# A change to a kernel

A Trainium2 kernel in raw Bass. Each change is traced through the code before it is run; then its result is given, and at the end why.

## The inputs

From the reference program:

~~~python
D_MODEL = 1024
BATCH = 1
SEQ = 256
DEPTH = 2
HEAD_DIM = 64
NA_HEADS = 8
DIFF_HEADS = 4
GQA_Q_HEADS = 8
GQA_KV_HEADS = 2
BRANCH_WIDTH = 512
N_BRANCHES = 3
D_FF = 2816
GRID_W = 64
NA_WIN_ROWS = 8
NA_WIN_COLS = 16
WINDOW = 128
BLOCK = 128
T5_BUCKETS = 32
T5_MAX_DIST = 128
T5_HEADS = DIFF_HEADS + GQA_Q_HEADS
NEG_INF = -1e30
EPS = 1e-6
PROJ_SPLITS = (
    NA_HEADS * HEAD_DIM, NA_HEADS * HEAD_DIM, NA_HEADS * HEAD_DIM,
    DIFF_HEADS * 2 * HEAD_DIM, DIFF_HEADS * 2 * HEAD_DIM, DIFF_HEADS * 2 * HEAD_DIM,
    GQA_Q_HEADS * HEAD_DIM, GQA_KV_HEADS * HEAD_DIM, GQA_KV_HEADS * HEAD_DIM,
)
W_IN_COLS = sum(PROJ_SPLITS)
PROJ_OFFSETS = tuple(sum(PROJ_SPLITS[:i + 1]) for i in range(len(PROJ_SPLITS) - 1))
CHUNK = 64
N_MEM = 256
N_A_LAYERS = DEPTH // 2
N_B_LAYERS = DEPTH - N_A_LAYERS
MAIN_WIDTH = 3 * D_MODEL // 4
MEM_WIDTH = D_MODEL // 4
MIX_WIDTH = MAIN_WIDTH + MEM_WIDTH
HG_HEAD_DIM = 128
HG_HEADS = MAIN_WIDTH // HG_HEAD_DIM
MEM_HEADS = 4
def setup_inputs(seed=0):
    out = dict(first_inputs(seed))
    for name, value in second_inputs(seed + 1).items():
        if name != "x":
            out[name + "_2"] = value
    return out
def setup_inputs(seed=0):
    import zlib
    import numpy as np
    out = dict(_drawn_inputs(seed))
    spreads = {}
    factors = {'b_gate': 8.0,
     'na_rpb': 3.627,
     'diff_subln_g': 3.693,
     'gqa_sink': 8.0,
     'ffn1_norm_2': 4.724,
     'mix_norm_2': 3.891,
     'mem_norm_2': 8.0,
     'mem_q_gain_2': 8.0,
     'mem_k_gain_2': 8.0,
     'hgrn_o_gain_2': 5.566,
     'fox_q_gain_2': 25.037,
     'kv_norm_2': 8.0,
     'fox_f_bias_2': 5.952,
     'fox_k_gain_2': 21.96,
     'ffn2_norm_2': 5.561}
    for name, (base, spread) in spreads.items():
        noise = np.random.default_rng([zlib.crc32(name.encode()), seed]).standard_normal(out[name].shape)
        drawn = base * np.exp(spread * noise) if base else spread * noise
        out[name] = __import__('jax').numpy.asarray(drawn.astype(out[name].dtype))
    for name, factor in factors.items():
        out[name] = (out[name] * factor).astype(out[name].dtype)
    return out
~~~

## The kernel

This version passes the check below. Parts that the changes do not touch are left out, as marked.

~~~python
import math
from contextlib import ExitStack
import numpy as np
import concourse.bass as bass
from concourse import mybir
F32 = mybir.dt.float32
F32R = mybir.dt.float32r
ALU = mybir.AluOpType
ACT = mybir.ActivationFunctionType
AX_X = mybir.AxisListType.X
P = 128
D_MODEL = 1024
SEQ = 256
DEPTH = 2
D_FF = 2816
KT = D_MODEL // P
FT = D_FF // P
TT = SEQ // P
HD = 64
# ... lines 20 to 27 left out
C_ID, C_BLK, C_PRE, C_ONE, C_NAM, C_SEG, C_LEFT, C_HM, C_CAUS, C_HOT, C_GM, C_END = np.cumsum(
    [0, P, P, P, P, GRID_W, 7 * P, P, 7 * HD, TT * SEQ, 512, 512]).tolist()
R_NORM, R_FINAL, R_FFN1, R_MIX, R_MEM, R_KV, R_FFN2 = 0, 48, 56, 72, 88, 104, 112
# ... lines 31 to 76 left out
        self.fill = [0] * 8
# ... lines 78 to 91 left out
def mixed_transformer(nc, A, C, out):
# ... lines 93 to 162 left out
    with ExitStack() as ctx:
        def sb(name, shape, dt=F32):
            return ctx.enter_context(nc.sbuf_tensor(name, shape, dt))
        def sem(name):
            return ctx.enter_context(nc.semaphore(name))
        ring_base = (nc.sbuf_base + 31) // 32 * 32
        sb("weights", [P, RING * SLOT + 8])
# ... lines 170 to 172 left out
        xT = sb("xT", [P, KT, SEQ])
# ... lines 174 to 177 left out
        accT = sb("accT", [P, 2, 2, SEQ])
        cst = sb("cst", [P, C_SEG])
        rows = sb("rows", [P, 2, P])
        cols = sb("cols", [P, 2, P])
        epsc = sb("epsc", [P, 1])
        memk = sb("memk", [P, DEPTH, 2, SEQ])
# ... lines 184 to 196 left out
        hll = nc.alloc_sbuf_tensor_at("hll", [P, 2, TT, P], F32R, offset=qn_base)
# ... lines 198 to 201 left out
        def at(name, off, shape, dt=F32):
            n = 4
            for s in shape[1:]:
                n *= s
            assert off + n <= ARENA - 32, (name, off + n)
            return nc.alloc_sbuf_tensor_at(name, shape, dt, offset=base + off)
        K = 1024
        natl = at("natl", 0, [P, 2, TT, D_MODEL])
        hot = at("hot", 16 * K, [P, 1024])
# ... lines 211 to 217 stand in the diff
        rstdm = at("rstdm", 74 * K, [P, SEQ])
        ssq = at("ssq", 81 * K, [P, 4])
        sqw = at("sqw", 56 * K, [P, 2, SEQ])
        rstdf = at("rstdf", 58 * K, [P, SEQ])
        onat = at("onat", 0, [P, TT, D_MODEL])
        act = at("act", 0, [P, FT, 2 * SEQ], F32R)
# ... lines 224 to 230 left out
        mrg = at("mrg", 59 * K, [P, KT, 2 * SEQ], F32R)
# ... lines 232 to 265 left out
        ps = ctx.enter_context(nc.psum_tensor("ps", [P, 8, 512], F32))
        ident, blk, pre, one = (cst[:, c:c + P] for c in (C_ID, C_BLK, C_PRE, C_ONE))
        gain = lambda tile, row: cols[:, tile, row:row + 1]
        raw_in = [sem(f"raw_in{i}") for i in range(RING)]
        hi_done, lo_done = sem("hi_done"), sem("lo_done")
        slot_done = sem("slot_done")
        acc_copied = sem("acc_copied")
        summed = sem("summed")
        acc_free = sem("acc_free")
        z_post = sem("z_post")
        gate_done = sem("gate_done")
        x_ready = sem("x_ready")
        sq_ready, sum_done, rstd_ready = sem("sq_ready"), sem("sum_done"), sem("rstd_ready")
        final_rstd = sem("final_rstd")
        h_hi, h_lo = sem("h_hi"), sem("h_lo")
# ... lines 281 to 284 left out
        filled = [sem(f"filled{i}") for i in range(8)]
        drained = [sem(f"drained{i}") for i in range(8)]
# ... lines 287 to 289 left out
        f_gate, lf_done = sem("f_gate"), sem("lf_done")
        hx_ready, hs_ready = sem("hx_ready"), sem("hs_ready")
        ho_sq, ho_rs, ho_n = sem("ho_sq"), sem("ho_rs"), sem("ho_n")
        hl_hi, seg_ready = sem("hl_hi"), sem("seg_ready")
        hs_half, hn_rs, hn_mul, hg_mul = sem("hs_half"), sem("hn_rs"), sem("hn_mul"), sem("hg_mul")
# ... lines 295 to 301 stand in the diff
        rows_turned, cols_in = sem("rows_turned"), sem("cols_in")
        ssq_done, diag_ready = sem("ssq_done"), sem("diag_ready")
        mk_sq, mk_rs = sem("mk_sq"), sem("mk_rs")
        small_exp = sem("small_exp")
        nat_turned, t5_done = sem("nat_turned"), sem("t5_done")
        lb_ready, fz_ready, fz_log, fl_ready = sem("lb_ready"), sem("fz_ready"), sem("fz_log"), sem("fl_ready")
        gate_out, gate_in = sem("gate_out"), sem("gate_in")
        o_ready, out_sem = sem("o_ready"), sem("out_sem")
        dve_link = sem("dve_link")
        block = ctx.enter_context(nc.Block())
        vecs = [(0, R_NORM, 0, A["norm_g"].rearrange("l j (k p) -> (l j k) p", p=P)),
# ... lines 313 to 319 stand in the diff
                (1, R_LB, 0, A["hgrn_lb_logits_2"].rearrange("l (k p) -> (l k) p", p=P)),
                (1, R_HG, 0, A["hgrn_o_gain_2"]),
                (1, R_SUB, 0, A["diff_subln_g"]),
                (1, R_FB, 116, A["fox_f_bias_2"].rearrange("(a n) -> a n", a=1))]
        for c in (0, HD):
            vecs += [(1, R_MQ, c, A["mem_q_gain_2"]), (1, R_MK, c, A["mem_k_gain_2"]), (1, R_FQ, c, A["fox_q_gain_2"]),
                     (1, R_FK, c, A["fox_k_gain_2"].rearrange("(a n) -> a n", a=1))]
        N_VEC = sum(v[0] for v in vecs) + 3
        def slot_sources(kind, arg, s):
            if kind == "start":
                return k_tiles(A["w_mem_kv_2"][s // 2])[:, :, SEQ * (s % 2):SEQ * (s % 2) + SEQ]
            if kind == "mix":
                w, s = (A["w_in"], s) if s < 15 else (A["w_gate"], s - 15)
# ... lines 333 to 344 left out
            if kind == "fox":
                c = SEQ * (6, 0, 1, 2, 3, 4, 5)[s]
                return k_tiles(A["w_in_b_2"][0])[:, :, c:c + SEQ]
# ... lines 348 to 354 left out
        @block.sync
        def _(sp):
            n = Place()
            def load(g, r, src):
                if not isinstance(g, int) or g >= RING:
# ... lines 360 to 367 stand in the diff
                if kind == "ffn":
                    w_gate, w_up, w_down = ffn_w[arg[0]]
                    def pair(i, j):
                        for m, w in enumerate((w_gate, w_up)):
                            load(n.g + 2 * i + m, (n.g + 2 * j + m) % RING, k_tiles(w)[:, :, bass.ds(i * SEQ, SEQ)])
                    ring_loop(sp, FT // 2, pair)
                    for s in range(FT // 2):
                        g = n.g + FT + s
                        load(g, g % RING, slot_sources("down", w_down, s))
# ... lines 377 to 385 stand in the diff
                sp.wait_ge(o_ready, 2 * t + 2)
                sp.dma_start(out[0].rearrange("(t p) d -> p t d", p=P)[:, t, :], onat[:, t, :]).then_inc(out_sem, 16)
            sp.wait_ge(out_sem, 16 * TT)
        @block.gpsimd
        def _(pool):
            n = Place()
            nc.gpsimd.memset(rows[:, :, :], 0.0).then_inc(zeroed, 1)
# ... lines 393 to 395 left out
            for tile, row, c, src in vecs:
                if tile == 1:
                    k, m = src.shape
                    pool.dma_start(rows[row:row + k, tile, c:c + m], src).then_inc(vec_in, 16)
            pool.dma_start(relb[:, :], A["rel_bias_table"]).then_inc(vec_in, 16)
            lam = A["diff_lambda"]
            pool.dma_start(lamp[:, :, :, :], bass.AP(lam.tensor, 0, [[0, P], [4 * HD, DEPTH], [HD, 4], [1, HD]])).then_inc(vec_in, 16)
            pool.dma_start(sinkc[:, :, :], bass.AP(A["gqa_sink"].tensor, 0, [[0, P], [8, DEPTH], [1, 8]])).then_inc(vec_in, 16)
            for l in range(DEPTH):
                pool.dma_start(rpbp[0:120, l, 48:79], A["na_rpb"][l].rearrange("h r c -> (h r) c")).then_inc(small_in, 16)
# ... lines 406 to 408 left out
            pool.dma_start(rpb_tab.rearrange("l r c -> r l c"), rpbp[0:120, :, :]).then_inc(tab_out, 16)
            pool.wait_ge(t5_done, 1)
            pool.dma_start(t5_tab, t5s[0:12, :]).then_inc(tab_out, 16)
            pool.wait_ge(tab_out, 32)
# ... lines 413 to 415 left out
            for kind, *arg in PLAN:
# ... lines 417 to 443 left out
                elif (kind, *arg[:1]) == ("ffn", 3):
                    pool.wait_ge(slot_done, n.g)
                    pool.dma_start(hcst[:, :], C[:, C_SEG:C_CAUS]).then_inc(hcst_in, 16)
                elif (kind, *arg[:1]) == ("ffn", 5):
                    pool.wait_ge(slot_done, n.g)
                    pool.dma_start(caus[:, :, :], C[:, C_CAUS:C_HOT].rearrange("p (a n) -> p a n", a=TT)).then_inc(hcst_in, 16)
                elif (kind, *arg[:1]) == ("ffn", 6):
# ... lines 451 to 453 left out
                    pool.dma_start(fb[:, 1], bass.AP(gate_tab.tensor, 0, [[0, P], [SEQ, 12], [1, SEQ]])).then_inc(gate_in, 16)
                n.g += SLOTS.get(kind, 0)
        @block.tensor
        def _(pe):
            n = Place()
            mm = nc.tensor.matmul
            def fill(b):
                if n.fill[b]:
                    pe.wait_ge(drained[b], n.fill[b])
                n.use(b)
            stats_due = []
            def statistics():
# ... lines 466 to 469 left out
                if what == "both":
                    mm(ps[:, 4, 0:SEQ], one, sqw[:, 0, :], start=True, stop=True)
                    mm(ps[:, 4, SEQ:], one, sq[:, 0, :], start=True, stop=True).then_inc(filled[4], 1)
# ... lines 473 to 478 left out
            def weights(g):
                pe.wait_ge(lo_done, g + 1)
            def acc_bank(e):
                if not isinstance(e, int) or e >= 2:
                    pe.wait_ge(summed, e - 1)
            def upper(dst, r, col, rhs, first):
                mm(dst, whi[:, r, col:col + P], rhs, start=first, stop=False, skip_group_check=True)
            def lower(dst, r, col, rhs, last):
                return mm(dst[:, 0:SEQ], wlo[:, r, col:col + P], rhs[:, 0:SEQ], start=False, stop=last, skip_group_check=True)
# ... lines 488 to 509 left out
            def token_slot(g, e, bank, src, hooks=None, waits=None):
                weights(g)
                acc_bank(e)
                for k in range(KT):
                    if waits:
                        waits(k)
                    w_hi, w_lo = (w[:, g % RING, k * SEQ:(k + 1) * SEQ] for w in (whi, wlo))
                    for t in range(TT):
                        dst = ps[:, bank, t * SEQ:(t + 1) * SEQ]
                        hi, lo = (src[:, k, b + t * P:b + (t + 1) * P] for b in (0, SEQ))
                        mm(dst, hi, w_hi, start=k == 0 and t == 0, stop=False, skip_group_check=True)
                        mm(dst, hi, w_lo, start=False, stop=False, skip_group_check=True)
                        last = mm(dst, lo, w_hi, start=False, stop=k == KT - 1, skip_group_check=True)
                    if hooks and k in hooks:
                        hooks[k]()
                last.then_inc(slot_done, 1)
# ... lines 526 to 533 left out
            def narrow_duo(g, rhs, waits, first):
# ... lines 535 to 541 left out
                for k in range(first, KT):
                    waits(k)
                    last = narrow((k,), g, 0, rhs)
                last.then_inc(slot_done, 1)
                narrow(range(4, KT), g + 1, 1, rhs).then_inc(slot_done, 1)
            def slot(g, gr, e, er, rhs, nts=(0, 1), hooks=None, waits=None):
                weights(g)
                acc_bank(e)
                for k in range(KT):
                    if waits:
                        waits(k)
                    last = part((k,), gr, er, rhs, nts)
                    if hooks and k in hooks:
                        hooks[k]()
                last.then_inc(slot_done, 1)
                if waits and stats_due:
                    statistics()
            def duo(g, e, rhs, waits, first, second=4, order=tuple(range(KT))):
# ... lines 560 to 562 left out
                for k in order[:first]:
                    waits(k)
# ... lines 565 to 570 left out
                for k in order[first:]:
                    waits(k)
                    last = part((k,), g, e, rhs, ends=ends)
                last.then_inc(slot_done, 1)
                part(order[second:], g + 1, e + 1, rhs, ends=ends).then_inc(slot_done, 1)
            def h_in(k):
                if k % 2 == 0:
                    pe.wait_ge(h_lo, 4 * (n.h - 1) + k // 2 + 1)
# ... lines 579 to 585 left out
            def qk_norm(src=qn, b=7):
# ... lines 587 to 589 left out
                mm(ps[:, b, :], blk, src[:, :, :].rearrange("p a n -> p (a n)"), start=True, stop=True).then_inc(filled[b], 1)
            def unit_steps(units, L, PT, queries, keys, values, ready):
# ... lines 592 to 621 left out
                def turn(u, c):
                    if 0 <= u < len(units) and not (c and units[u][0] == "diff"):
# ... lines 624 to 627 left out
                        for t in range(TT):
                            for a in range(TT):
                                last = nc.tensor.transpose(ps[:, b, t * SEQ + (1 - a) * P:t * SEQ + (2 - a) * P],
                                                           L[:, u % 2, c, a, t * P:(t + 1) * P], ident)
                        last.then_inc(filled[b], 1)
                        turned.setdefault(u, []).append((b, n.fill[b]))
                return mid, end, value_fill
            for kind, *arg in PLAN:
                if kind == "start":
                    def turn_in(i, j):
                        for k in (2 * j, 2 * j + 1):
                            for t in range(TT):
# ... lines 640 to 679 stand in the diff
                    n.h += 1
                elif kind == "ffn":
                    duo(n.g, n.e, h, h_in, 6)
                    if n.f == 0:
                        pe.wait_ge(mk_sq, 1)
                        for l, b in enumerate((7, 5)):
                            fill(b)
                            mm(ps[:, b, :], blk, qm[:, l].rearrange("p a n -> p (a n)"), start=True, stop=True).then_inc(filled[b], 1)
# ... lines 688 to 703 left out
                    for s in range(FT // 2):
                        weights(n.g + s)
                        r = (n.g + s) % RING
                        if s == 0:
                            for m in range(2):
                                pe.wait_ge(summed, n.e - 1 + m)
# ... lines 710 to 745 left out
                        last.then_inc(slot_done, 1)
# ... lines 747 to 749 left out
                elif kind == "mix":
                    e0 = n.e
                    def ready(k):
                        unit = MIX_UNITS[k][0]
                        pe.wait_ge(acc_free, e0 + {"na": 4, "diff": 10, "gqa": 15}[unit])
# ... lines 755 to 757 left out
                    for s in range(27):
                        step = MIX_STEPS.index(s) if s in MIX_STEPS else None
                        def between():
                            if s - 1 in V_SLOTS:
                                pe.wait_ge(acc_free, e0 + s)
# ... lines 763 to 804 left out
                elif kind == "out":
                    rhs, waits = (mrg, mrg, yh, yf)[arg[0]], h_in
                    if arg[0] == 2:
                        def waits(k):
# ... lines 809 to 858 left out
                elif kind == "hgrn":
                    e0 = n.e
                    turn_fill = {}
                    def head(what, hh, t):
# ... lines 863 to 910 left out
                        else:
                            root = hroot if hh == 1 else sq[:, 6:8, :]
# ... lines 913 to 931 left out
                    for s in range(2, 13):
                        if s == 2:
                            qk_norm()
                        hooks = {2 * p + 1: (lambda p=p: turn_at(s, p)) for p in range(3)}
# ... lines 936 to 956 left out
                elif kind == "fox":
                    q0 = n.q
# ... lines 959 to 1002 left out
                    for s in range(2, 7):
# ... lines 1004 to 1013 left out
                        hooks = {1: lambda: scores(i), 2: lambda: values(i - 2), 3: third,
                                 5: lambda: scores(i + 1), 6: lambda: values(i - 1)}
                        if s == 2:
                            hooks = {2: third, 3: lambda: qk_norm(sq[:, 6:8, :])}
# ... lines 1018 to 1032 left out
        def _(act_e):
            n = Place()
            fn = nc.scalar.activation
            guard = [None, None]
            def load_log():
                nc.scalar.preload_act_table_set("natural_log")
            def split(g, gr):
                if isinstance(g, int) and g >= TOTAL:
                    return
                act_e.wait_ge(raw_in[gr % RING], 4 * g + (16 - 4 * (gr % RING)))
                if not isinstance(g, int) or g >= RING:
                    act_e.wait_ge(slot_done, g - (RING - 1))
                fn(whi[:, gr % RING, :], raw[:, gr % RING, :], ACT.Copy).then_inc(hi_done, 1)
            stats_due = []
            def mean_log():
                n.use(4)
                act_e.wait_ge(filled[4], n.fill[4])
                if stats_due and stats_due[0] == "both":
                    fn(rstd[:, 0:SEQ], ps[:, 4, 0:SEQ], ACT.Ln, bias=gain(1, R_EPS), scale=1.0 / D_MODEL)
                    fn(rstdf[:, :], ps[:, 4, SEQ:], ACT.Ln, bias=epsc[:, 0:1], scale=1.0 / D_MODEL).then_inc(drained[4], 1)
                else:
                    m = SEQ + 2 if stats_due and stats_due[0] == "values" else SEQ
                    fn(rstd[:, 0:m], ps[:, 4, 0:m], ACT.Ln, bias=epsc[:, 0:1], scale=1.0 / D_MODEL).then_inc(drained[4], 1)
            def mean_root():
# ... lines 1057 to 1059 left out
                fn(rstd[:, 0:m], rstd[:, 0:m], ACT.Exp, scale=-0.5).then_inc(rstd_ready, 1)
                if what == "both":
                    fn(rstdf[:, :], rstdf[:, :], ACT.Exp, scale=-0.5).then_inc(final_rstd, 1)
            def norm_pair(j, row, x=None, src=xT, dst=h):
                act_e.wait_ge(x_ready, (n.x if x is None else x) + j + 1)
                for k in (2 * j, 2 * j + 1):
                    last = fn(dst[:, k, 0:SEQ], src[:, k, :], ACT.Copy, scale=gain(0, row + k))
                last.then_inc(h_hi, 1)
            def squares(j, x=None):
                act_e.wait_ge(x_ready, (n.x if x is None else x) + j + 1)
                fn(sq[:, 2 * j:2 * j + 2, :], xT[:, 2 * j:2 * j + 2, :], ACT.Square).then_inc(sq_ready, 1)
            def copy_out(g, c, e, er, only=None):
                if stats_due:
                    mean_log()
                if guard[c % 2]:
                    act_e.wait_ge(*guard[c % 2])
                act_e.wait_ge(slot_done, g + 1)
                b = 2 * (er % 2)
                if only is not None:
                    fn(accT[:, c % 2, only, :], ps[:, b + only, SEQ:], ACT.Copy).then_inc(acc_copied, 1)
                else:
                    fn(accT[:, c % 2, :, :], ps[:, b:b + 2, SEQ:], ACT.Copy).then_inc(acc_copied, 1)
                if stats_due:
                    mean_root()
            def token_out(g, bank, dst, scales):
                act_e.wait_ge(slot_done, g + 1)
                for t in range(TT):
                    last = fn(dst[:, t, :], ps[:, bank, t * SEQ:(t + 1) * SEQ], ACT.Copy, scale=scales[:, t:t + 1])
                last.then_inc(acc_copied, 1)
            def rsqrt(dst, srcs, width, drains, done):
                load_log()
                for b, (d, src) in zip(drains, srcs):
                    act_e.wait_ge(filled[b], n.fill[b])
                    fn(d, src, ACT.Ln, bias=epsc[:, 0:1], scale=1.0 / width).then_inc(drained[b], 1)
                for b in drains:
                    act_e.wait_ge(drained[b], n.fill[b])
                fn(dst, dst, ACT.Exp, scale=-0.5).then_inc(done, 1)
# ... lines 1097 to 1109 left out
            def rows_out(dst, src, b=6, scale=1.0):
                n.use(b)
                act_e.wait_ge(filled[b], n.fill[b])
                fn(dst, src, ACT.Copy, scale=scale).then_inc(drained[b], 1)
            def unit_steps(units, L, PT, y, ytile):
# ... lines 1115 to 1142 left out
                def end(k):
                    turned(k - 1, 0)
                    if 0 <= k - 2 < len(units):
                        u = k - 2
                        b = unit_banks(units[u][0], u)[2]
                        act_e.wait_ge(filled[b], n.use(b))
                        if units[u][0] == "diff":
                            fn(sq[:, u, :], ps[:, b, 0:SEQ], ACT.Copy).then_inc(drained[b], 1)
                        else:
# ... lines 1152 to 1157 stand in the diff
                    k, m = src.shape
# ... lines 1159 to 1192 stand in the diff
                    n.use(3)
                    n.use(5)
                    n.use(6)
                    split(5, 5)
                    token_out(3, 2, memv[:, 1], ssq)
                    guard[1] = (acc_free, 4)
                    fn(qm[:, 0], memk[:, 0], ACT.Square)
                    act_e.wait_ge(acc_free, 3)
                    fn(qm[:, 1], memk[:, 1], ACT.Square).then_inc(mk_sq, 1)
# ... lines 1202 to 1208 stand in the diff
                    stats_due.append(arg[0] if arg else "one")
                elif kind == "norm":
                    act_e.wait_ge(slot_done, n.g)
                    for j in range(4):
                        norm_pair(j, arg[0], n.x - 4)
                    n.h += 1
                elif kind == "normed":
                    n.h += 1
                elif kind == "ffn":
                    q0 = FT // 2 * n.f
                    for w in guard:
                        if w:
                            act_e.wait_ge(*w)
# ... lines 1222 to 1229 stand in the diff
                        fn(accT[:, c % 2], accT[:, c % 2], ACT.Silu).then_inc(silu_done, 1)
                        if not isinstance(i, int) or i or q0:
                            act_e.wait_ge(act_lo, q0 + i)
                        copy_out(g + 1, c + 1, e + 1, er + 1)
                        split(g + 2 + AHEAD, gr + 2 + AHEAD)
                        act_e.wait_ge(prod_ready, q0 + i + 1)
                        fn(act[:, bass.ds(2 * i, 2), 0:SEQ], accT[:, (c + 1) % 2], ACT.Copy).then_inc(act_hi, 1)
                        if not isinstance(i, int) or i < FT // 2 - 1:
                            copy_out(g + 2, c, e + 2, er)
                            split(g + 3 + AHEAD, gr + 3 + AHEAD)
# ... lines 1240 to 1245 stand in the diff
                        for l, b in enumerate((7, 5)):
                            n.use(b)
                            act_e.wait_ge(filled[b], n.fill[b])
                            fn(qm[:, l].rearrange("p a n -> p (a n)"), ps[:, b, :], ACT.Ln, bias=epsc[:, 0:1], scale=1.0 / HD)\
                                .then_inc(drained[b], 1)
                        for b in (7, 5):
                            act_e.wait_ge(drained[b], n.fill[b])
                        fn(qm[:, :], qm[:, :], ACT.Exp, scale=-0.5).then_inc(mk_rs, 1)
# ... lines 1254 to 1257 left out
                    if arg[0] == 6:
# ... lines 1259 to 1261 left out
                        fn(fz[:, 1, :], fz[:, 1, :], ACT.Exp, scale=-1.0).then_inc(fz_log, 1)
                        act_e.wait_ge(fz_log, 2)
                        load_log()
                        fn(fz[:, 1, :], fz[:, 1, :], ACT.Ln, bias=one[:, 0:1]).then_inc(fz_log, 1)
                        roots = ((sq[:, 6:8, :], 7), (qn, 5))
                        for d, b in roots:
                            act_e.wait_ge(filled[b], n.use(b))
                            fn(d[:, :, :].rearrange("p a n -> p (a n)"), ps[:, b, :], ACT.Ln, bias=epsc[:, 0:1],
                               scale=1.0 / HD).then_inc(drained[b], 1)
                        for d, b in roots:
                            act_e.wait_ge(drained[b], n.fill[b])
                            fn(d[:, :, :], d[:, :, :], ACT.Exp, scale=-0.5).then_inc(qn_rs, 1)
# ... lines 1274 to 1294 left out
                elif kind == "mix":
                    l = arg[0]
                    mid, end = unit_steps(MIX_UNITS, Lmix, PTmix, ymix, lambda k: k)
                    def gate(s):
                        if s >= 15:
                            t = accT[:, (n.c + s) % 2]
                            act_e.wait_ge(acc_free, n.e + s + 1)
# ... lines 1302 to 1307 left out
                    for s in range(27):
# ... lines 1309 to 1316 left out
                        if s in TOKEN_SLOTS:
                            v = TOKEN_SLOTS[s] * P
                            act_e.wait_ge(rstd_ready, n.n)
# ... lines 1320 to 1330 left out
                elif kind == "branch":
                    Lw = Lmix[:, 0].rearrange("p c a n -> p (c a n)")
                    for s in range(6):
# ... lines 1334 to 1340 left out
                        if s == 2:
                            act_e.wait_ge(ho_n, n.o)
                            fn(ymix[:, 4:8, 0:SEQ], sq[:, 4:8, :], ACT.Copy).then_inc(y_hi, 1)
# ... lines 1344 to 1375 left out
                elif kind == "hgrn":
                    def head(what, hh, t):
# ... lines 1378 to 1391 left out
                        elif what == "sums":
# ... lines 1393 to 1395 left out
                            root = hroot if hh // 2 == 1 else sq[:, 6:8, :]
# ... lines 1397 to 1400 left out
                        else:
                            root = hroot if hh == 1 else sq[:, 6:8, :]
# ... lines 1403 to 1421 left out
                    for s in range(13):
# ... lines 1423 to 1449 left out
                        if s == 1:
# ... lines 1451 to 1453 left out
                            fn(qn[:, :, :].rearrange("p a n -> p (a n)"), ps[:, b, :], ACT.Ln, bias=epsc[:, 0:1],
                               scale=1.0 / HD).then_inc(drained[b], 1)
# ... lines 1456 to 1491 left out
                elif kind == "fox":
# ... lines 1493 to 1533 left out
                    for s in range(7):
# ... lines 1535 to 1542 left out
                        elif s == 2:
                            load_log()
                            for d, b in ((qn, 3), (sq[:, 6:8, :], 7)):
                                act_e.wait_ge(filled[b], n.use(b))
                                fn(d[:, :, :].rearrange("p a n -> p (a n)"), ps[:, b, :], ACT.Ln, bias=epsc[:, 0:1],
                                   scale=1.0 / HD).then_inc(drained[b], 1)
# ... lines 1549 to 1580 left out
        def _(dve):
# ... lines 1582 to 1587 left out
            def split(g, gr):
                if isinstance(g, int) and g >= TOTAL:
                    return
                dve.wait_ge(hi_done, g + 1)
                v.tensor_tensor(wlo[:, gr % RING, :], raw[:, gr % RING, :], whi[:, gr % RING, :].bitcast(F32), ALU.subtract)\
                    .then_inc(lo_done, 1)
            def acc(er):
                return ps[:, 2 * (er % 2):2 * (er % 2) + 2, 0:SEQ]
            def add_up(dst, c, e, er, cr=None, scaled=True, root=None):
                dve.wait_ge(acc_copied, c + 1)
                v.tensor_tensor(dst, acc(er), accT[:, (c if cr is None else cr) % 2], ALU.add).then_inc(summed, 1)
                dve.wait_ge(summed, e + 1)
                if not scaled:
                    return
                if root is None:
                    dve.wait_ge(rstd_ready, n.n)
                v.tensor_tensor(dst, dst, rstd2 if root is None else root, ALU.mult).then_inc(acc_free, 1)
            def token_taken(c, e):
                dve.wait_ge(acc_copied, c + 1)
                dve.wait_ge(summed, e)
                v.memset(tick[:, 0:1], 0.0).then_inc(summed, 1)
                dve.wait_ge(acc_free, e)
                v.memset(tick[:, 1:2], 0.0).then_inc(acc_free, 1)
            rstd2 = bass.AP(rstd[:, :].tensor, rstd[:, :].offset, [rstd[:, :].ap[0], [0, 2], [1, SEQ]])
            def norm_pair(j, row, src=xT, dst=h):
                dve.wait_ge(h_hi, 4 * n.h + j + 1)
                for k in (2 * j, 2 * j + 1):
                    last = v.scalar_tensor_tensor(dst[:, k, SEQ:], src[:, k, :], gain(0, row + k), dst[:, k, 0:SEQ].bitcast(F32),
                                                  ALU.mult, ALU.subtract)
                last.then_inc(h_lo, 1)
# ... lines 1618 to 1642 left out
            def unit_steps(units, L, y, ytile, layer=0):
                turned, logits_fill = {}, {}
                def mid(k):
                    if 0 <= k - 3 < len(units) and units[k - 3][0] not in ("diff", "mem"):
                        lower_part(k - 3)
                    if k < len(units):
                        kind, j, _ = units[k]
                        banks = unit_banks(kind, k)[0]
                        for c, b in enumerate(banks):
# ... lines 1652 to 1677 left out
                            if kind == "gqa":
# ... lines 1679 to 1682 left out
                                v.tensor_scalar(esnk[:, k % 2, c, :], m, sink, None, ALU.subtract).then_inc(l_ready, 1)
# ... lines 1684 to 1724 left out
            def small_vectors():
# ... lines 1726 to 1740 left out
                link(v.memset(cols[:, 1, R_EPS:R_EPS + 1], EPS * EPS))
                lb = cols[:, 1, R_LB:R_LB + 6]
                v.tensor_tensor(lbc[:, 0, :], lb, lb, ALU.subtract).then_inc(lb_ready, 1)
                dve.wait_ge(mk_rs, 1)
                for l in range(DEPTH):
                    v.scalar_tensor_tensor(memk[:, l], memk[:, l], gain(1, R_MK + l), qm[:, l], ALU.mult, ALU.mult)
# ... lines 1747 to 1749 left out
                link(v.tensor_tensor(lbc[:, 2, :], lbc[:, 1, :], lbc[:, 1, :], ALU.subtract))
                link(v.tensor_scalar(lbc[:, 3, :], lbc[:, 2, :], -1.0, 1.0, ALU.mult, ALU.add))
                for l in range(DEPTH):
                    lam_init = 0.8 - 0.6 * math.exp(-0.3 * l)
                    link(v.tensor_tensor(lamw[:, l, 4:5], lamw[:, l, 3:4], lamw[:, l, 2:3], ALU.subtract))
# ... lines 1755 to 1797 stand in the diff
                    n.use(5)
                    dve.wait_ge(filled[5], 1)
                    v.scalar_tensor_tensor(t5s[0:12, :], ps[0:12, 5, :], 1.0 / SCALE, hot[0:12, 512:1024],
# ... lines 1801 to 1817 stand in the diff
                elif kind == "norm":
                    for j in range(4):
                        norm_pair(j, arg[0])
                    n.h += 1
                elif kind == "normed":
                    n.h += 1
                elif kind == "ffn":
                    q0 = FT // 2 * n.f
                    b0, b1 = accT[:, n.c % 2], accT[:, (n.c + 1) % 2]
                    def gate_sums(i):
                        add_up(b0, n.c + 2 * i, n.e + 2 * i, n.e, n.c)
                    def pair(i, j):
                        g, gr = n.g + 2 * i, n.g + 2 * j
                        add_up(b1, n.c + 2 * i + 1, n.e + 2 * i + 1, n.e + 1, n.c + 1)
                        dve.wait_ge(acc_free, n.e + 2 * i + 2)
                        dve.wait_ge(silu_done, q0 + i + 1)
                        v.tensor_tensor(b1, b0, b1, ALU.mult).then_inc(prod_ready, 1)
                        split(g + 2 + AHEAD, gr + 2 + AHEAD)
                        dve.wait_ge(act_hi, q0 + i + 1)
                        a_t = act[:, bass.ds(2 * i, 2), :]
                        v.tensor_tensor(a_t[:, :, SEQ:], b1, a_t[:, :, 0:SEQ].bitcast(F32), ALU.subtract).then_inc(act_lo, 1)
# ... lines 1839 to 1847 left out
                    if arg[0] == 6:
                        dve.wait_ge(fz_log, 3)
                        v.tensor_tensor_scan(fz[:, 0, :], fz[:, 2, :], fz[:, 1, :], 0.0, ALU.add, ALU.subtract).then_inc(fl_ready, 1)
# ... lines 1851 to 1866 left out
                    for s in range(FT // 2):
# ... lines 1868 to 1875 left out
                        if arg[0] == 6 and s in (6, 7, 8, 9):
                            if s == 6:
                                dve.wait_ge(drained[6], gates_turned)
                                dve.wait_ge(hcst_in, 32)
                                dve.wait_ge(gate_in, 16)
                            gate_rows(range(3 * s - 18, 3 * s - 15))
                        if arg[0] == 4 and s == 6:
                            dve.wait_ge(hcst_in, 16)
# ... lines 1884 to 1886 left out
                        if arg[0] == 4 and 1 <= s <= 4:
# ... lines 1888 to 1891 left out
                            ins.then_inc(x_ready, 1)
                            n.x += 1
                        if s in (5, 10):
                            dve.wait_ge(x_ready, n.x + 2 * (s // 5) - 2)
                            pair = (s // 5 * 2 - 2, s // 5 * 2 - 1)
                            for j in pair:
                                if j < 3:
                                    dve.wait_ge(down_done, 3 * (n.f - 1) + j + 1)
                                else:
                                    dve.wait_ge(slot_done, n.g + s + 1)
# ... lines 1902 to 1905 left out
                                v.scalar_tensor_tensor(x2, ps[:, b:b + 2, 0:SEQ], 0.5, t, ALU.mult, ALU.add).then_inc(x_ready, 1)
# ... lines 1907 to 2042 left out
                elif kind == "hgrn":
# ... lines 2044 to 2086 left out
                    def normed(p):
                        dve.wait_ge(hn_rs, p + 1)
                        root = hroot if p == 1 else sq[:, 6:8, :]
# ... lines 2090 to 2337 left out
~~~

## The check

Each version is built for the chip and then run in the instruction-level simulator with its race detector on. The run must end, and the outputs must be finite and agree with the reference within bounds. A version can fail by a data race, a semaphore race, a deadlock, NaN or inf, wrong values, a read of memory that it has not written, or a refusal by the build. The simulator fills memory that was never written with NaN and refuses most reads of bytes that still belong to an earlier tile.

## Change 1, to the kernel above

~~~diff
--- before.py
+++ after.py
@@ -211,7 +211,8 @@
         t5s = at("t5s", 20 * K, [P, 512])
         rpbp = at("rpbp", 22 * K, [P, DEPTH, P])
         hm = at("hm", 24 * K, [P, DEPTH, KT, 2 * SEQ], F32R)
-        xm = at("xm", 56 * K, [P, KT, SEQ])
+        gmr = at("gmr", 56 * K, [16, P])
+        gmem = at("gmem", 57 * K, [P, 16])
         qm = at("qm", 64 * K, [P, DEPTH, 2, SEQ])
         junk = at("junk", 68 * K, [P, D_MODEL])
         diag = at("diag", 72 * K, [P, 4, P])
@@ -295,7 +296,8 @@
         bias_in = [sem(f"bias_in{i}") for i in range(4)]
         bias_masked = sem("bias_masked")
         nat_in = [sem("nat_in0"), sem("nat_in1")]
-        cst_in, hot_in, hcst_in = sem("cst_in"), sem("hot_in"), sem("hcst_in")
+        id_in, cst_in, hot_in, hcst_in = sem("id_in"), sem("cst_in"), sem("hot_in"), sem("hcst_in")
+        gmr_in, gm_turned, gm_in = sem("gmr_in"), sem("gm_turned"), sem("gm_in")
         vec_in, gain_in = sem("vec_in"), sem("gain_in")
         tab_out = sem("tab_out")
         zeroed, small_in = sem("zeroed"), sem("small_in")
@@ -313,7 +315,6 @@
                 (0, R_FINAL, 0, A["final_g"].rearrange("(k p) -> k p", p=P)),
                 (0, R_FFN1, 0, A["ffn1_norm_2"].rearrange("l (k p) -> (l k) p", p=P)),
                 (0, R_MIX, 0, A["mix_norm_2"].rearrange("l (k p) -> (l k) p", p=P)),
-                (0, R_MEM, 0, A["mem_norm_2"].rearrange("l (k p) -> (l k) p", p=P)),
                 (0, R_KV, 0, A["kv_norm_2"].rearrange("(k p) -> k p", p=P)),
                 (0, R_FFN2, 0, A["ffn2_norm_2"].rearrange("l (k p) -> (l k) p", p=P)),
                 (1, R_BG, 0, A["b_gate"].rearrange("l (k p) -> (l k) p", p=P)),
@@ -360,8 +361,8 @@
                     sp.wait_ge(slot_done, g - (RING - 1))
                 dst = raw[:, r, :].rearrange("p (k n) -> p k n", k=src.shape[1])
                 sp.dma_start(dst, src).then_inc(raw_in[r], 16)
+            sp.dma_start(cst[:, C_ID:C_ID + P], C[:, C_ID:C_ID + P]).then_inc(id_in, 16)
             sp.dma_start(natl[:, 0], A["mem_2"][0].rearrange("(t p) d -> p t d", p=P)).then_inc(nat_in[0], 16)
-            sp.dma_start(cst[:, :], C[:, 0:C_SEG]).then_inc(cst_in, 16)
             for kind, *arg in PLAN:
                 if kind not in SLOTS:
                     continue
@@ -377,9 +378,10 @@
                 else:
                     for s in range(SLOTS[kind]):
                         load(n.g + s, (n.g + s) % RING, slot_sources(kind, arg[0] if arg else 0, s))
-                        if kind == "start" and s == 0:
+                        if kind == "start" and s == 2:
                             sp.dma_start(natl[:, 1], A["x"][0].rearrange("(t p) d -> p t d", p=P)).then_inc(nat_in[1], 16)
-                        if kind == "start" and s == 1:
+                            sp.dma_start(cst[:, C_BLK:C_SEG], C[:, C_BLK:C_SEG]).then_inc(cst_in, 16)
+                        if kind == "start" and s == 3:
                             sp.dma_start(hot[:, :], C[:, C_HOT:C_END]).then_inc(hot_in, 16)
                 n.g += SLOTS[kind]
             for t in range(TT):
@@ -640,40 +642,51 @@
                                 last = nc.tensor.transpose(ps[:, 4 + j, (k % 2) * SEQ + t * P:(k % 2) * SEQ + (t + 1) * P],
                                                            natl[:, i, t, k * P:(k + 1) * P], ident)
                         last.then_inc(nat_turned, 1)
-                    pe.wait_ge(cst_in, 16)
+                    pe.wait_ge(id_in, 16)
+                    pe.wait_ge(gmr_in, 16)
+                    nc.tensor.transpose(ps[:, 3, 0:16], gmr[:, :], ident[0:16, 0:16]).then_inc(gm_turned, 1)
                     pe.wait_ge(nat_in[0], 16)
-                    turn_in(0, 0)
-                    turn_in(0, 1)
-                    pe.wait_ge(gain_in, 16 * (len(vecs) + 3 - N_VEC))
-                    nc.tensor.transpose(ps[:, 3, 0:P], rows[:, 0, :], ident).then_inc(rows_turned, 1)
-                    turn_in(0, 2)
-                    turn_in(0, 3)
+                    for j in range(4):
+                        turn_in(0, j)
+                    pe.wait_ge(hi_done, 1)
                     n.h = 1
-                    slot(0, 0, 0, 0, hm[:, 0], waits=h_in)
-                    pe.wait_ge(cols_in, 1)
-                    pe.wait_ge(diag_ready, 1)
-                    fill(3)
-                    mm(ps[:, 3, :], one, diag[:, :, :].rearrange("p a n -> p (a n)"), start=True, stop=True).then_inc(filled[3], 1)
-                    pe.wait_ge(nat_in[1], 16)
-                    pe.wait_ge(x_ready, 4)
-                    for j in range(4):
-                        turn_in(1, j)
+                    for k in range(KT):
+                        h_in(k)
+                        for nt in range(2):
+                            upper(ps[:, nt, :], 0, k * SEQ + nt * P, hm[:, 0, k, :], k == 0)
+                    weights(0)
+                    for k in range(KT):
+                        for nt in range(2):
+                            last = lower(ps[:, nt, :], 0, k * SEQ + nt * P, hm[:, 0, k, :], k == KT - 1)
+                    last.then_inc(slot_done, 1)
+                    def turn_x():
+                        pe.wait_ge(gain_in, 16 * (len(vecs) + 3 - N_VEC))
+                        nc.tensor.transpose(ps[:, 3, P:2 * P], rows[:, 0, :], ident).then_inc(rows_turned, 1)
+                        pe.wait_ge(h_lo, 8)
+                        pe.wait_ge(nat_in[1], 16)
+                        for j in range(4):
+                            turn_in(1, j)
+                    def token_factors():
+                        pe.wait_ge(cols_in, 1)
+                        pe.wait_ge(cst_in, 16)
+                        pe.wait_ge(diag_ready, 1)
+                        fill(3)
+                        mm(ps[:, 3, :], one, diag[:, :, :].rearrange("p a n -> p (a n)"), start=True, stop=True).then_inc(filled[3], 1)
                     def later_vectors():
-                        pe.wait_ge(x_ready, 8)
+                        pe.wait_ge(x_ready, 4)
                         pe.wait_ge(vec_in, 16 * N_VEC)
                         fill(6)
                         nc.tensor.transpose(ps[:, 6, 0:P], rows[:, 1, :], ident).then_inc(filled[6], 1)
                         pe.wait_ge(hot_in, 16)
                         fill(5)
                         mm(ps[0:12, 5, :], relb[:, :], hot[0:32, 0:512], start=True, stop=True).then_inc(filled[5], 1)
-                    pe.wait_ge(drained[3], 1)
-                    token_slot(1, 1, 2, hm[:, 0], {5: later_vectors})
+                    token_slot(1, 1, 2, hm[:, 0], {5: turn_x})
                     n.h = 2
-                    slot(2, 2, 2, 2, hm[:, 1], waits=h_in)
-                    token_slot(3, 3, 2, hm[:, 1])
+                    slot(2, 2, 2, 2, hm[:, 1], hooks={4: token_factors}, waits=h_in)
+                    token_slot(3, 3, 2, hm[:, 1], {3: later_vectors})
                     n.h = 3
                     n.g = n.e = 4
-                    n.x = 8
+                    n.x = 4
                 elif kind == "stats":
                     stats_due.append(arg[0] if arg else "one")
                 elif kind in ("norm", "normed"):
@@ -1152,6 +1165,7 @@
                             fn(y[:, ytile(u), 0:SEQ], ps[:, b, 0:SEQ], ACT.Copy).then_inc(y_hi, 1)
                     turned(k - 1, 1)
                 return mid, end
+            act_e.dma_start(gmr[:, :], A["mem_norm_2"].rearrange("l (k p) -> (l k) p", p=P)).then_inc(gmr_in, 16)
             act_e.wait_ge(zeroed, 3)
             for tile, row, c, src in vecs:
                 if tile == 0:
@@ -1159,34 +1173,41 @@
                     act_e.dma_start(rows[row:row + k, tile, c:c + m], src).then_inc(gain_in, 16)
             for kind, *arg in PLAN:
                 if kind == "start":
-                    def token_sums(i):
+                    def token_sums(i, ts=range(TT)):
                         act_e.wait_ge(nat_in[i], 16)
-                        for t in range(TT):
+                        for t in ts:
                             fn(junk[:, :], natl[:, i, t, :], ACT.Square, accum_out=ssq[:, 2 * i + t:2 * i + t + 1]).then_inc(ssq_done, 1)
                             act_e.wait_ge(ssq_done, 2 * i + t + 1)
-                    token_sums(0)
-                    act_e.wait_ge(cols_in, 1)
-                    norm_pair(0, R_MEM, 0, xm, hm[:, 0])
+                    def mem_pair(l, j):
+                        act_e.wait_ge(nat_turned, j + 1)
+                        for i in range(2):
+                            k = 2 * j + i
+                            last = fn(hm[:, l, k, 0:SEQ], ps[:, 4 + j, i * SEQ:(i + 1) * SEQ], ACT.Copy,
+                                      scale=gmem[:, KT * l + k:KT * l + k + 1])
+                        last.then_inc(h_hi, 1)
+                    token_sums(0, range(1))
+                    act_e.wait_ge(gm_in, 1)
+                    for j in range(4):
+                        mem_pair(0, j)
                     split(0, 0)
-                    for j in range(1, 4):
-                        norm_pair(j, R_MEM, 0, xm, hm[:, 0])
+                    token_sums(0, range(1, 2))
                     split(1, 1)
+                    for j in range(4):
+                        mem_pair(1, j)
+                    split(2, 2)
+                    copy_out(0, 0, 0, 0)
                     token_sums(1)
                     load_log()
                     fn(ssq[:, :], ssq[:, :], ACT.Ln, bias=epsc[:, 0:1], scale=1.0 / D_MODEL).then_inc(ssq_done, 1)
                     act_e.wait_ge(ssq_done, 5)
                     fn(ssq[:, :], ssq[:, :], ACT.Exp, scale=-0.5).then_inc(ssq_done, 1)
-                    split(2, 2)
-                    copy_out(0, 0, 0, 0)
-                    guard[0] = (acc_free, 1)
-                    for j in range(4):
-                        norm_pair(j, R_MEM + KT, 0, xm, hm[:, 1])
                     split(3, 3)
                     act_e.wait_ge(ssq_done, 6)
                     token_out(1, 2, memv[:, 0], ssq)
-                    guard[1] = (acc_free, 2)
+                    guard[0] = (acc_free, 1)
+                    act_e.wait_ge(cols_in, 1)
                     for j in range(4):
-                        norm_pair(j, R_NORM, 4)
+                        norm_pair(j, R_NORM, 0)
                     copy_out(2, 2, 2, 2)
                     guard[0] = (acc_free, 3)
                     split(4, 4)
@@ -1202,7 +1223,7 @@
                     n.h = 3
                     n.n = 1
                     n.g = n.e = n.c = 4
-                    n.x = 8
+                    n.x = 4
                 elif kind == "stats":
                     n.n += 1
                     load_log()
@@ -1222,8 +1243,6 @@
                     guard[:] = [None, None]
                     if q0:
                         act_e.wait_ge(act_lo, q0)
-                    else:
-                        act_e.wait_ge(tab_out, 32)
                     def pair(i, j):
                         g, gr, e, er, c = n.g + 2 * i, n.g + 2 * j, n.e + 2 * i, n.e, n.c
                         act_e.wait_ge(acc_free, e + 1)
@@ -1240,6 +1259,8 @@
                     split(n.g + AHEAD, n.g + AHEAD)
                     copy_out(n.g, n.c, n.e, n.e)
                     split(n.g + 1 + AHEAD, n.g + 1 + AHEAD)
+                    if not q0:
+                        act_e.wait_ge(tab_out, 32)
                     ring_loop(act_e, FT // 2, pair, peel=0 if q0 else 2)
                     if n.f == 0:
                         load_log()
@@ -1755,43 +1776,56 @@
                     link(v.tensor_scalar(lamw[:, l, 4:5], lamw[:, l, 4:5], -lam_init, None, ALU.add))
             for kind, *arg in PLAN:
                 if kind == "start":
-                    def take(j, i, dst):
-                        dve.wait_ge(nat_turned, 4 * i + j + 1)
-                        v.tensor_copy(dst[:, 2 * j:2 * j + 2, :].rearrange("p a n -> p (a n)"), ps[:, 4 + j, :]).then_inc(x_ready, 1)
-                        dve.wait_ge(x_ready, 4 * i + j + 1)
-                    take(0, 0, xm)
-                    take(1, 0, xm)
+                    def mem_pair(l, j):
+                        dve.wait_ge(h_hi, 4 * l + j + 1)
+                        for i in range(2):
+                            k = 2 * j + i
+                            last = v.scalar_tensor_tensor(hm[:, l, k, SEQ:], ps[:, 4 + j, i * SEQ:(i + 1) * SEQ],
+                                                          gmem[:, KT * l + k:KT * l + k + 1],
+                                                          hm[:, l, k, 0:SEQ].bitcast(F32), ALU.mult, ALU.subtract)
+                        last.then_inc(h_lo, 1)
+                    def take(j):
+                        dve.wait_ge(nat_turned, 4 + j + 1)
+                        v.tensor_copy(xT[:, 2 * j:2 * j + 2, :].rearrange("p a n -> p (a n)"), ps[:, 4 + j, :]).then_inc(x_ready, 1)
+                    dve.wait_ge(gm_turned, 1)
+                    v.tensor_copy(gmem[:, :], ps[:, 3, 0:16]).then_inc(gm_in, 1)
+                    dve.wait_ge(gm_in, 1)
+                    for j in range(4):
+                        mem_pair(0, j)
+                    split(0, 0)
+                    split(1, 1)
+                    for j in range(4):
+                        mem_pair(1, j)
+                    split(2, 2)
+                    dve.wait_ge(acc_copied, 1)
+                    v.tensor_tensor(memk[:, 0], acc(0), accT[:, 0], ALU.add).then_inc(summed, 1)
                     dve.wait_ge(rows_turned, 1)
-                    v.tensor_copy(cols[:, 0, :], ps[:, 3, 0:P]).then_inc(cols_in, 1)
-                    take(2, 0, xm)
-                    take(3, 0, xm)
-                    dve.wait_ge(cols_in, 1)
-                    norm_pair(0, R_MEM, xm, hm[:, 0])
-                    split(0, 0)
-                    for j in range(1, 4):
-                        norm_pair(j, R_MEM, xm, hm[:, 0])
-                    n.h = 1
-                    split(1, 1)
+                    v.tensor_copy(cols[:, 0, :], ps[:, 3, P:2 * P]).then_inc(cols_in, 1)
+                    for j in range(4):
+                        take(j)
                     dve.wait_ge(ssq_done, 6)
                     for i in range(4):
                         last = v.tensor_scalar(diag[:, i, :], ident, ssq[:, i:i + 1], None, ALU.mult)
                     last.then_inc(diag_ready, 1)
-                    split(2, 2)
+                    split(3, 3)
                     n.use(3)
                     dve.wait_ge(filled[3], 1)
                     v.tensor_copy(rstdm[:, :], ps[:, 3, 0:SEQ])
                     v.tensor_copy(rstd[:, 0:SEQ], ps[:, 3, SEQ:]).then_inc(rstd_ready, 1)
+                    n.n = 1
+                    dve.wait_ge(rstd_ready, 1)
+                    rstdm2 = bass.AP(rstdm[:, :].tensor, rstdm[:, :].offset, [rstdm[:, :].ap[0], [0, 2], [1, SEQ]])
                     v.memset(ssum[:, 0, 0, :], 0.0).then_inc(drained[3], 1)
-                    n.n = 1
+                    dve.wait_ge(summed, 1)
+                    v.tensor_tensor(memk[:, 0], memk[:, 0], rstdm2, ALU.mult).then_inc(acc_free, 1)
+                    token_taken(1, 1)
+                    dve.wait_ge(cols_in, 1)
+                    n.h = 2
                     for j in range(4):
-                        take(j, 1, xT)
-                    rstdm2 = bass.AP(rstdm[:, :].tensor, rstdm[:, :].offset, [rstdm[:, :].ap[0], [0, 2], [1, SEQ]])
-                    add_up(memk[:, 0], 0, 0, 0, root=rstdm2)
-                    for j in range(4):
-                        norm_pair(j, R_MEM + KT, xm, hm[:, 1])
-                    n.h = 2
-                    split(3, 3)
-                    token_taken(1, 1)
+                        norm_pair(j, R_NORM)
+                    n.h = 3
+                    add_up(memk[:, 1], 2, 2, 2, root=rstdm2)
+                    split(4, 4)
                     n.use(6)
                     dve.wait_ge(filled[6], 1)
                     v.tensor_copy(cols[:, 1, :], ps[:, 6, 0:P]).then_inc(drained[6], 1)
@@ -1801,17 +1835,12 @@
                                            ALU.mult, ALU.add).then_inc(t5_done, 1)
                     v.memset(ssum[:, 0, 1, :], 0.0).then_inc(drained[5], 1)
                     dve.wait_ge(drained[6], 1)
-                    for j in range(4):
-                        norm_pair(j, R_NORM)
-                    n.h = 3
-                    add_up(memk[:, 1], 2, 2, 2, root=rstdm2)
-                    split(4, 4)
                     split(5, 5)
                     token_taken(3, 3)
                     n.use(7)
                     n.use(5)
                     n.g = n.e = n.c = 4
-                    n.x = 8
+                    n.x = 4
                 elif kind == "stats":
                     n.use(4)
                     n.n += 1
~~~

### Trace

1. The diff, in order.
 - Arena: `xm` (56K to 64K) goes; `gmr` [16,128] at 56K and `gmem` [128,16] at 57K come.
 - Semaphores `id_in`, `gmr_in`, `gm_turned`, `gm_in` are added.
 - `vecs` loses the `R_MEM` row block.
 - SP splits the `cst` load: identity first (`id_in`), the rest after start slot 2 (`cst_in`); `natl[:, 1]` moves to slot 2 and `hot` to slot 3.
 - PE: gain transpose into bank 3, four memory turns, slot 0 split into an upper and a lower pass; `turn_x` and `token_factors` become hooks, and the hook `later_vectors` moves to slot 3.
 - ACT: `gmr` DMA, `mem_pair` straight from PSUM, a new order, and the `tab_out` wait moved.
 - DVE: `mem_pair`, `take`, `memk[:, 0]` summed early and scaled later. `n.x` becomes 4.

2. Space. `gmr` takes 512 bytes at 56K, `gmem` 64 bytes at 57K. `hm` is 2*8*512*4 = 32K from 24K, ending at 56K exactly. `qm` starts at 64K. `sqw` overlaps the new tiles but belongs to a later statistics step. `natl` ends at 16K, where `hot` begins. No overlap while live.

3. Who writes the gains? The ACT queue DMAs 16 rows into `gmr`. PE waits `gmr_in` 16 and `id_in` 16, then transposes [16,128] with `ident[0:16, 0:16]` into `ps[:, 3, 0:16]`. DVE waits `gm_turned` and writes all 16 columns of `gmem`; ACT and DVE both wait `gm_in` 1. Column `KT * l + k` runs 0 to 15, matching the `(l k)` rows. Every read has a writer.

4. Does the removed vector upset a count? `N_VEC` is the number of tile-1 vectors plus 3, so `len(vecs) + 3 - N_VEC` is the number of tile-0 vectors. That drops by one with the DMA. `vec_in` is unchanged.

5. Who covers the late `cst` part? `token_factors` waits `cst_in` before using `one`; all later `blk` uses on PE follow it. DVE's `ident` in `diag` follows `gm_turned`, itself after `id_in`. ACT's `one[:, 0:1]` bias comes far later, behind PE products.

6. Memory halves. ACT `mem_pair(0, j)` waits `nat_turned` j+1, reads bank 4+j and brings `h_hi` to 1..4. DVE waits that value, reads one PSUM input plus an SBUF input (legal: at most one PSUM tensor input) and brings `h_lo` to 1..4. For l=1 the values are 5..8 on both. PE with `n.h = 1` waits `h_lo` 1..4 in slot 0; slot 2 with `n.h = 2` waits 5..8. For the norm, ACT makes 9..12 and DVE with `n.h = 2` waits 9..12.

7. Is a PSUM bank touched by ACT and DVE at once? ACT `mem_pair(1, 0)` reads bank 4, and DVE `mem_pair(0, 0)` also reads bank 4. No printed wait makes ACT's second round follow DVE's first. The Trainium skill's PSUM page counts read against read on one bank and quadrant as a collision. Between them ACT runs `split(0, 0)` (2048 elements, about 1.9 us), a 1024-element square and `split(1, 1)`. DVE, released by the fourth `h_hi`, needs two 256-element operations, under 1 us. In the opposite direction, DVE `mem_pair(1, j)` waits for ACT's read of that bank. The data are only read, so there is no conflicting value, and in time the accesses lie microseconds apart. This remains a residual risk, not a demonstrated race.

8. Are banks 4 to 7 overwritten early? `turn_x` waits `h_lo` 8, after both DVE rounds, each of which waited on ACT. DVE `take(j)` waits `nat_turned` 5..8 and brings `x_ready` to 1..4. `later_vectors` waits `x_ready` 4 before writing banks 6 and 5. Closed.

9. Bank 3. The rows transpose writes columns 128..255 in slot 1, after `weights(1)` needs `lo_done` 2; DVE read columns 0..15 before those splits. The factor product waits `cols_in` 1, so DVE has taken the rows. The removed `drained[3]` wait: bank 3 is next an accumulator at e=5, behind `summed` 3 or 4, which DVE raises after reading bank 3. Closed.

10. Slot 0. All `upper` products wait `hi_done` 1 and `h_lo`; k=0 starts each of banks 0 and 1 with 512 columns. `lower` follows `lo_done` 1, with k=7 last. Columns `k*256 + nt*128` end at 2048. Operands match the helper's form.

11. `memk[:, 0]`: DVE waits `acc_copied` 1, adds and sets `summed` 1, so slot 2 may reuse banks 0 and 1. After `filled[3]`, it waits `rstd_ready` 1 and `summed` 1, multiplies by `rstdm` and sets `acc_free` 1. `token_taken(1, 1)` makes both 2, after `acc_copied` 2. `add_up` at e=2 waits `acc_copied` 3 and makes both 3; `token_taken(3, 3)` makes them 4. ACT's copy of c=2 into `accT[:, 0]` waits `acc_free` 1. ACT reads `memk[:, 0]` for `qm` after that same wait.

12. Deadlock? PE at slot 2, k=4 waits `diag_ready`. DVE needs `ssq_done` 6 and, before it, `rows_turned` from slot 1. ACT reaches `ssq_done` 6 after `copy_out(0)` (needs `slot_done` 1) and `nat_in[1]`, which SP sends without any wait. DVE then needs `hi_done` 4, which ACT issues next. `filled[3]` comes from PE. ACT's `copy_out(2)` needs `acc_free` 1, given after `filled[3]`. PE slot 3 needs `summed` 2 and `lo_done` 4, both before DVE's wait for `filled[6]`. DVE's `split(4, 4)` precedes that wait and needs ACT `split(4, 4)`: `slot_done` 1 and the fifth load, both available. No cycle.

13. ACT sums: `ssq_done` goes 1, 2, 3, 4, then 5 and 6. Columns 0, 1 are memory and 2, 3 are x; `diag` maps them to `rstdm` and `rstd`. `token_out` waits 6 before using `ssq` as scale.

14. `tab_out` moved: the guarded overlap is `act` (0 to 44K) over `t5s` and `rpbp`. The earlier `copy_out` writes only `accT`, splits write `whi`; the first `act` write is inside `pair`, after the wait. `n.x = 4` on PE, ACT and DVE matches the four `x_ready` increments left.

15. Weighing: waits and counts balance on all engines and no wait cycle appears. The riskiest new access is the shared reading of banks 4 to 7; overwriting is closed by `pe.wait_ge(h_lo, 8)`, while read against read is separated only by about 5 us of ACT work. The forecast is a pass, with a bank conflict as the main alternative.

Verdict before the run: it passes the check (chance of passing: 77 in 100).

### Result

The version failed with a data race.

~~~text
PsumBankConflict: PSUM bank conflict (core 0): Activation READ(ps) and the earlier DVE READ(ps) both use PSUM bank 4, partitions 0-31, and nothing orders them: the earlier instruction is DVE instruction #3 and engine Activation is only synchronized with DVE instructions through #1.
Prior Instruction I-14913 : DVE TensorScalarPtr out=[dt.float32r@hm_57_set+768:[[8192, 128], [1, 256]]] in=[dt.float32@ps_set+2304:[[4096, 128], [1, 256]], dt.float32@gmem_59_set+1:[[16, 128], [1, 1]], dt.float32@hm_57_set+512:[[8192, 128], [1, 256]]] op0=AluOpType.mult reverse0=False op1=AluOpType.subtract reverse1=False apply_transpose=False is_tensor_scalar_addr=False is_scalar_tensor_tensor=True is_tensor_tensor_scan=False negate_second_output=False  update:S[h_lo]++1
Current Instruction I-12044 : ACT Activation wait:S[nat_turned]>=1 out=[dt.float32r@hm_57_set+4096:[[8192, 128], [1, 256]]] in=[dt.float32@ps_set+2048:[[4096, 128], [1, 256]], 0, dt.float32@gmem_59_set+8:[[16, 128], [1, 1]], 0] func=ActivationFunctionType.Copy 
~~~

## Trying a fix

Step 7 found it: ACT's `hm` offset 4096 and `gmem` column 8 are `mem_pair(1, 0)`; DVE's offsets 768 and 2304 are the second half of `mem_pair(0, 0)`. Duration orders nothing. ACT's second round needs `h_lo` at `j + 1`, on all four banks.

~~~diff
--- before.py
+++ after.py
@@ -1181,4 +1181,6 @@
                     def mem_pair(l, j):
                         act_e.wait_ge(nat_turned, j + 1)
+                        if l:
+                            act_e.wait_ge(h_lo, j + 1)
                         for i in range(2):
                             k = 2 * j + i
~~~

`h_lo` reaches `j + 1` only after both DVE reads of bank 4+j in the first round, so ACT's second read follows them. DVE's first round needs only `gm_in` and `h_hi` 1 to 4, all supplied before ACT waits, so no cycle arises. No count or space changes. The remaining risk is a second fault, in the reordered start or in left-out lines that use `n.x`, which this conflict hid. Chance of passing: 83 in 100.

The patched version passed the check.

The pass confirms that `h_lo` at `j + 1` closes the conflict with no new deadlock; the patched version was not run on a chip. The patch cures the fault and gives up only ACT's freedom to start a second-round pair before DVE's two first-round reads of that bank are done. No other place needs mending to pass the check.

## Why change 1 failed

The rule that decides, stated by both the message and the Trainium skill's PSUM page, is that two engines may not access one bank and quadrant unordered, reads included. Before the change DVE alone read these banks in the start step: `take` copied each to `xm` or `xT`, and ACT read the SBUF copy after `x_ready`.

On a chip an actual overlap raises `PSUM_COLLISION` and mostly corrupts the reads. ACT's copies and its square lie between the rounds, so an overlap is unlikely, and harm is not run.

The trace in hindsight. Step 7 found the exact pair and then discounted it. It wrote "The data are only read, so there is no conflicting value", while the PSUM skill page says colliding readers mostly get wrong data, read against read included. It also let an estimate of microseconds stand in for an order; the race detector asks for a chain of waits, and the result reports this bank conflict as a data race.

Step 7 also has DVE "released by the fourth `h_hi`". For bank 4 the release is `dve.wait_ge(h_hi, 4 * l + j + 1)` with value 1. Step 15 repeats the argument from time by saying read against read is "separated only by about 5 us of ACT work" and still forecasting a pass. Step 8's closing of the overwrite stands, and the patched version passes without touching it.

To carry over. When a change lets ACT and DVE both read PSUM directly instead of through an SBUF copy, list each bank's accesses and check that a chain of waits orders, one way or the other, every two from different engines that share a quadrant, two reads included; elapsed time does not count as an order.
